# A change to a kernel

A Trainium2 kernel in Tile. Each change is traced through the code before it is run; then its result is given, and at the end why.

## The inputs

From the reference program:

~~~python
D_MODEL = 1024
BATCH = 1
SEQ = 256
DEPTH = 2
CTX_LEN = 256
GRID_W = 64
N_MIXERS = 2
D_FF = 4 * D_MODEL
S5_GROUP_CH = 16
S5_GROUPS = D_MODEL // S5_GROUP_CH
S5_STATE = 64
S5_DT_MIN = 1e-3
S5_DT_MAX = 1e-1
GDN_KEY_HEADS = 8
GDN_VALUE_HEADS = 16
GDN_HEAD_DIM = 128
GDN_QK_DIM = GDN_KEY_HEADS * GDN_HEAD_DIM
GDN_V_DIM = GDN_VALUE_HEADS * GDN_HEAD_DIM
GDN_CHUNK = 64
GDN_CONV = 5
GDN_IN_DIM = 2 * GDN_QK_DIM + 2 * GDN_V_DIM + 4 * GDN_VALUE_HEADS
N_S5_LAYERS = (DEPTH + 1) // 2
N_GDN_LAYERS = DEPTH // 2
NORM_EPS = 1e-6
kernel_name = 'hybrid_s5_gated_deltanet_dit'
~~~

The reference program's inputs, by name, type and shape:

~~~text
x: float32 [1, 256, 1024]
c: float32 [1, 1024]
ctx: float32 [1, 256, 1024]
c_ctx: float32 [1024]
ada_w: float32 [2, 1024, 6144]
ada_b: float32 [2, 6144]
norm1_w: float32 [2, 1024]
norm2_w: float32 [2, 1024]
mlp_w1: float32 [2, 1024, 4096]
mlp_w2: float32 [2, 4096, 1024]
s5_lam_re: float32 [1, 2, 64, 64]
s5_lam_im: float32 [1, 2, 64, 64]
s5_log_dt: float32 [1, 2, 64]
s5_b_re: float32 [1, 2, 64, 64, 16]
s5_b_im: float32 [1, 2, 64, 64, 16]
s5_c_re: float32 [1, 2, 64, 16, 64]
s5_c_im: float32 [1, 2, 64, 16, 64]
s5_d: float32 [1, 1024]
s5_w_glu: float32 [1, 1024, 2048]
gdn_w_in: float32 [1, 1024, 6208]
gdn_conv_w: float32 [1, 5, 4096]
gdn_a_log: float32 [1, 2, 16]
gdn_dt_bias: float32 [1, 2, 16]
gdn_onorm_w: float32 [1, 128]
gdn_w_out: float32 [1, 2048, 1024]
final_norm_w: float32 [1024]
~~~

## The kernel

This version passes the check below. Parts that the changes do not touch are left out, as marked.

~~~python
from contextlib import ExitStack
import numpy as np
import concourse.bass as bass
import concourse.tile as tile
from concourse import mybir
from concourse._compat import with_exitstack
F32 = mybir.dt.float32
F32R = mybir.dt.float32r
F16 = mybir.dt.float16
BF16 = mybir.dt.bfloat16
AF = mybir.ActivationFunctionType
OP = mybir.AluOpType
# ... lines 13 to 18 left out
        self.slots = {}
        self.slot = {}
# ... lines 21 to 150 left out
        self.gen, self.prio, self.after, self.eng = gen, prio, [a for a in after if a], eng
        self.end, self.ready, self.gate = None, 0.0, None
        self.held = False
def drive(clock, tasks, grain=0.25, until=None):
    live = [t for t in tasks if t.end is None]
    while live and not (until and all(t.end is not None for t in until)):
# ... lines 157 to 249 left out
    live = [[x[2] if len(x) > 2 else 0, x[1], x[0]] for x in gens]
    live = [[s * n, n, g] for s, n, g in live]
# ... lines 252 to 263 left out
class K:
    def __init__(self, ctx, tc, ins, outs):
        self.tc, self.nc, self.I, self.O = tc, Timed(tc), ins, outs
# ... lines 267 to 274 left out
        self.naux = 0
# ... lines 276 to 279 left out
    def bank(self, name, tag="bank", **kw):
        return self.ps.tile([128, 512], F32, name=name, tag=tag, **kw)
    def pin(self, ins):
        return self.tc.keep_in_program_order(ins)
# ... lines 284 to 316 left out
    def ada(self, l, b, pool):
        nc = self.nc
        acc = self.bank(f"ada{l}{b}", "ada", bufs=1)
# ... lines 320 to 342 left out
        tp = self.bank(f"adat{l}{b}", "aux", bufs=self.naux) if self.naux else self.bank(f"adat{l}{b}")
# ... lines 344 to 494 left out
    def s5_we(self, b):
# ... lines 496 to 498 left out
        eb = self.ebx[b] = self.bank("ebx", "hold", bufs=2)[:, 0:256].rearrange("p (k l d g) -> p k l d g", k=2, l=8, d=2)
# ... lines 500 to 516 left out
    def s5_in(self, b):
        nc = self.nc
        for d in range(2):
            Sin = []
            for q in range(2):
                yield from self.Sslots.take()
                tp = self.bank("sint")
# ... lines 524 to 533 left out
            xp = self.bank("xin")
# ... lines 535 to 571 left out
    def s5_k(self, p, late):
# ... lines 573 to 576 left out
        for e in range(2):
            b = 2 * p + e
            Vv, W0, C0 = self.Vt[b], self.W0[b], self.C0[b]
            sp = self.bank("strip")
# ... lines 581 to 603 left out
        for e in range(2):
            b = 2 * p + e
            yp = self.bank("yl")
# ... lines 607 to 642 left out
    def s5_u(self, pool):
# ... lines 644 to 653 left out
        mp = self.bank("mod5")
# ... lines 655 to 681 left out
    def s5_out(self, b, s):
# ... lines 683 to 689 left out
        yp = self.bank("yp", "hold", bufs=2)
# ... lines 691 to 743 left out
class K2(K):
    def wsplit(self, src, shape, eng):
        nc = self.nc
        raw = self.wraw.tile([128, 1024], F32, name="wraw", tag="wraw")
# ... lines 748 to 759 left out
    def gate_bcast(self, l, vec, streams, scale, gates, name, tag=None, pool=None):
        nc = self.nc
        b, h = divmod(vec, 2)
        row = (pool or gates).tile([128, 512], F32, name=name + "r", **(dict(tag="Hs" if pool is self.late else "hf", bufs=2) if pool else {}))
        nc.sync.dma_start(row, self.arow[l, b])
        out = {}
        for s in streams:
            sel = (C_SELX, C_SELC)[s]
            g = out[s] = gates.tile([128, 1024], F32, name=f"{name}{s}", **(dict(tag=name) if pool else {}))
            for jj in range(2):
                j = 2 * h + jj
                ps = self.bank("gb", tag or "aux", bufs=self.naux) if tag or self.naux else self.bank("gb")
                nc.tensor.matmul(ps, self.consts[32 * j:32 * j + 32, sel:sel + 128], row[32 * j:32 * j + 32], start=True, stop=True)
                nc.vector.tensor_scalar(g[:, jj * 512:jj * 512 + 512], ps, scale, None, op0=OP.mult)
        return out
# ... lines 775 to 785 left out
    def norm_tile(self, pool, xt, l, vec, sc, s, hh, hl, t):
# ... lines 787 to 794 left out
        for half in range(2):
            tp = self.bank("ntp", "aux", bufs=self.naux)
# ... lines 797 to 807 left out
            o = [h[:, t // 2, 4 * half:4 * half + 4, cs] for h in (hh, hl)]
# ... lines 809 to 813 left out
            raw = self.wraw.tile([128, 1024], F32, name="wraw", tag="wraw")
# ... lines 815 to 848 left out
    def glu(self, s, pool):
        nc = self.nc
        g1 = self.gate_bcast(0, 2, (1 - s,), 0.5, self.gl, "g1", pool=pool)[1 - s]
        yield
        for cg in range(4):
            ps = [self.bank("glu") for _ in range(2)]
# ... lines 855 to 876 left out
    def mlp(self, pool, hh, hl, xr, gate, order, done):
# ... lines 878 to 881 left out
        def second(g, h1):
            h1h, h1l = h1
            ws = self.stream.get(4)
            for t in order:
                for dh in range(2):
                    ps = self.bank("w2")
# ... lines 888 to 899 left out
        for g in range(8):
# ... lines 901 to 904 left out
            def first(ft, s):
                if ft not in banks:
                    banks[ft] = self.bank("w1")
                fs = slice(ft * 128, ft * 128 + 128)
                o = banks[ft] if s is None else banks[ft][:, 256 * s:256 * s + 256]
                for dt in range(8):
                    wh, wl = ws[dt // 2]
                    self.mm3(o, wh[:, dt % 2, fs], wl[:, dt % 2, fs], self.cols(hh, dt, s), self.cols(hl, dt, s), dt == 0, dt == 7)
# ... lines 913 to 930 left out
    def final(self, pool, xl):
# ... lines 932 to 936 left out
        for t in range(2):
            nc.scalar.activation(y[:, t], xl[t], AF.Square, accum_out=ss[:, t:t + 1])
        r = self.rpow(ss, 2, 1.0 / D)
        for t in range(2):
            nc.vector.scalar_tensor_tensor(y[:, t], xl[t], r[:, t:t + 1], fw, op0=OP.mult, op1=OP.mult)
            nc.sync.dma_start(self.O[t * 128:t * 128 + 128], y[:, t])
def s5_phase(ctx, k):
    nc = k.nc
    with ExitStack() as cs:
# ... lines 946 to 956 left out
        def ecs(b):
            p = k.bank("ecx")[:, 0:256]
# ... lines 959 to 969 left out
        VD = ()
        NV = 7
        we, ws, ins, V, Kk, outs = [], [], [], {}, {}, []
        k.early = E = k.pool(ce, "early", 1)
        k.ada_init(mid)
        lam = E.tile([128, 3, 64], F32, name="lam")
        nc.sync.dma_start(lam, k.I["lam"])
        nc.sync.dma_start(k.consts, k.I["consts"])
        ld = k.ada_load(0, 0, room)
        next(ld)
        k.sel = E.tile([128, 2, 320], F32, name="sel")
        nc.sync.dma_start(k.sel, k.I["sel"].rearrange("p a b c -> p a (b c)"))
        k.s5_wload(0)
        k.s5_vload(0, mid)
        nc.sync.dma_start(k.vecs, k.I["vecs"])
        s5d = mid.tile([128, 16], F32, name="s5d")
        nc.sync.dma_start(s5d, k.I["s5d"])
        for _ in range(3):
            next(ld)
        xg = k.s5_xn()
        for _ in range(8):
            next(xg)
        nc.gpsimd.memset(k.nsg[0:64], 1.0)
        nc.gpsimd.memset(k.nsg[64:128], -1.0)
        nc.gpsimd.tensor_tensor(k.dm, k.consts[:, C_MD:C_MD + 16].unsqueeze(1).to_broadcast([128, 16, 16]),
                                s5d.unsqueeze(2).to_broadcast([128, 16, 16]), op=OP.mult)
        k.s5_powers(lam)
        more = [(0, 1), (0, 2)]
        lds = T(seq(ld, *(k.ada_load(l, b) for l, b in more)), 0, [], "sync")
        a0 = T(k.ada(0, 0, mid), 0, [], "tensor")
        a1 = T(seq(*(k.ada(l, b, mid) for l, b in more)), 9, [a0], "tensor")
        xn = T(xg, 1, [], "vector")
        u = T(k.s5_u(mid), 2, [a0, xn], "vector")
        for b in range(8):
            we.append(T(k.s5_we(b), 2, we[-1:], "tensor"))
            ws.append(T(k.s5_w(b), 3, ws[-1:] + we[-1:], "vector"))
            ins.append(T(k.s5_in(b), 4, [ws[b], u] + ins[-2:-1], "tensor"))
        Ec = []
        for b in range(8):
            Ec.append(T(ecs(b), 1, Ec[-1:] + [V.get(b - 3)], "tensor"))
            if b >= NV:
                break
            V[b] = T(vgen(b), 5, [V.get(b - 1 - (b - 1 in VD)), Ec[b]], "gpsimd")
        k.Kslots = Slots(0)
        for p in range(NV // 2):
            Kk[p] = T(k.s5_k(p, mid), 7, [V[2 * p + 1], u, ws[2 * p + 1]], "tensor")
        rest = drive(k.clock, [lds, a0, a1, xn, u] + we + ws + ins + Ec + list(V.values()) + list(Kk.values()), until=ins + Ec)
        ce.close()
        k.late = k.pool(cs, "late", 1, reuse_waits="tile")
        k.yT = k.late.tile([128, 8, 512], F32, name="yT")
        k.ktp = k.pool(ck, "kt", 1, side="right", reuse_waits="tile")
        k.Kslots.free = NKT
        scan = [T(k.s5_scan(0, 31), 0, [], "vector"), T(k.s5_scan(31, 63), 0, [], "vector")]
        scan[0].after += ins
        scan[1].after = [scan[0]]
        for b in range(NV, 8):
            V[b] = T(vgen(b), 5, [V.get(b - 1 if b not in VD and b - 1 not in VD else b - 2), Ec[b]] if b not in VD else [Ec[b]], "vector" if b in VD else "gpsimd")
        for p in range(NV // 2, 4):
            Kk[p] = T(k.s5_k(p, mid), 2, [V[2 * p + 1]], "tensor")
        for b in range(8):
            outs.append(T(k.s5_out(b, 0), 1, [Kk[b // 2], scan[0]] + outs[-1:], "tensor"))
        rest = drive(k.clock, rest + scan + [V[b] for b in range(NV, 8)] + [Kk[p] for p in range(NV // 2, 4)] + outs,
                     until=outs + [a1, lds])
        ck.close()
        res = k.pool(ctx, "res", 1, side="right", reuse_waits="tile")
        xr = [res.tile([128, 1024], F32, name=f"xr{t}") for t in range(4)]
        for t in range(4):
            nc.sync.dma_start(xr[t], k.I["ctx" if t < 2 else "x"][t % 2 * 128:t % 2 * 128 + 128])
        cg = ctx.enter_context(ExitStack())
        k.glu_init(k.pool(cg, "glu", 1, side="right", reuse_waits="tile"), xr)
        blocks = [(k.I["w_glu"][cg, t], (2, 512)) for s in range(2) for cg in range(4) for t in range(4)]
        ld, sp = T(k.w_load(blocks), 0, [], "sync"), T(k.w_split(blocks), 0, [], "scalar")
        ys = [[], []]
        for b in range(8):
            ys[0].append(T(k.y_split(0, b), 0, [], "scalar"))
        for b in range(8):
            outs.append(T(k.s5_out(b, 1), 1, [Kk[b // 2], scan[1]] + outs[-1:], "tensor"))
            ys[1].append(T(k.y_split(1, b), 0, [outs[-1]], "scalar"))
        glu = T(k.glu(0, k.late), 4, [], "tensor")
        rest = drive(k.clock, rest + outs + ys[0] + ys[1] + [glu, ld, sp], until=ys[1] + [glu])
# ... lines 1050 to 1056 stand in the diff
    p = np.arange(128) % 64
    J, I = p[:, None], np.arange(64)[None, :]
    for d in range(2):
        c[:, M_INC + 64 * d:M_INC + 64 * d + 64] = np.where((I >= J, I <= J)[d], 0.0, NEG)
        a, b = (J, I) if d == 0 else (I, J)
        c[:, M_U + 64 * d:M_U + 64 * d + 64] = (I == J) | ((a % 2 == 0) & (b == a + 1))
        i, j = (J, I) if d == 0 else (I, J)
        for n, s in enumerate((2, 4, 8, 16, 32)):
            m = (i // (2 * s) == j // (2 * s)) & (i % (2 * s) >= s) & (j % (2 * s) < s)
            o = M_A + 64 * (5 * d + n)
            c[:, o:o + 64] = m | (I == J)
    c[:, M_ID:M_ID + 64] = I == J
    c[:, M_OFF:M_OFF + 64] = -1.0 * (I != J)
    r = np.arange(128)
    c[:, M_G] = np.where(r % 32 >= 16, 0.0, np.where(r < 64, -1.0, 1.0))
    c[:, M_G + 1] = (r % 32 < 16) & (r >= 64)
    return c
def host_layout2(i):
    out = host_weights(i)
    out["consts2"] = np.ascontiguousarray(host_consts2(), dtype=np.float32)
    return out
class K3(K2):
    def gdn_init(self, pool):
        nc, V, G = self.nc, self.nc.vector, self.nc.gpsimd
        P = self.g = pool
        c2 = self.c2 = P.tile([128, NCONST2], F32, name="c2")
        nc.sync.dma_start(c2, self.I["consts2"])
        self.cw = P.tile([128, 32, 5], F32, name="cw")
        nc.sync.dma_start(self.cw, self.I["conv"])
        self.onh = P.tile([128, 1], F32, name="on")
        nc.sync.dma_start(self.onh, self.I["onorm"])
        self.pp, self.npp = [], 0
        for n in range(2):
            t = P.tile([128, 524], F32, name=f"pp{n}")
            self.pin(G.memset(t, 0.0))
            self.pp.append(t)
        self.id16 = P.tile([128, 64], F16, name="id16")
        self.pin(G.tensor_copy(self.id16, c2[:, M_ID:M_ID + 64]))
        self.idm2 = P.tile([128, 128], F16, name="idm2")
        self.pin(G.tensor_scalar(self.idm2, self.ident, -2.0, None, op0=OP.mult))
        self.id1k = P.tile([128, 64], F32, name="id1k")
        self.pin(G.tensor_scalar(self.id1k, c2[:, M_ID:M_ID + 64], 1024.0, None, op0=OP.mult))
        V.tensor_scalar(self.cw, self.cw, 0.5, None, op0=OP.mult)
        V.tensor_scalar(self.onh, self.onh, 0.5, None, op0=OP.mult)
        self.nb, self.lo = [], []
        for n in range(2):
            for L, name in ((self.nb, "nb"), (self.lo, "lo")):
                L.append(P.tile([128, 8, 128], F16, name=f"{name}{n}"))
        self.cb = [self.bank(f"c{n}", f"c{n}", bufs=1) for n in range(NCH)]
        self.nhi, self.loeng = NHI, (G, V)
        self.wslot, self.hslot, self.wq = Slots(4), Slots(NHI), []
        self.pslot, self.cslot, self.fslot = Slots(NPR), Slots(2), Slots(2)
        self.oslot = [Slots(1) for _ in range(NCH)]
        self.v2 = []
        for x in range(NCH):
            self.v2.append([P.tile([128, 2, 128], F32, name=f"v2{x}{n}") for n in range(2)])
    def swapped(self, x, h, d, n):
        v = x[h, 1, d]
        ms = x.ap[1][0]
        return bass.AP(tensor=v.tensor, offset=v.offset, ap=[list(v.ap[0]), [2 * ms, 2], [-ms, 2], [1, n]])
    def gdn_gates(self, tmp, o):
        nc, V, G = self.nc, self.nc.vector, self.nc.gpsimd
        P, c2 = self.g, self.c2
        gc = tmp.tile([128, 2], F32, name="gc")
        nc.sync.dma_start(gc, self.I["gcol"])
        ps = o.pop("ps")
        room = iter(("ub0", "ub1", "ub0", "ub1", "ub0", "ub1", "N", "N"))
        def t():
            tag = next(room)
            return self.gw.tile([128, 512], F32, name="gt", tag=tag, bufs=2 if tag == "N" else NRB)
        gs, gm = c2[:, M_G:M_G + 1], c2[:, M_G + 1:M_G + 2]
        s, a, e = t(), t(), t()
        V.tensor_scalar(s, ps, gs, gc[:, 0:1], op0=OP.mult, op1=OP.add)
        self.pslot.give()
        V.scalar_tensor_tensor(a, s, -1.0, s, op0=OP.mult, op1=OP.max)
        nc.scalar.activation(e, a, AF.Exp, scale=-1.0)
        yield
        z, z2 = t(), t()
        q, r = a, t()
        V.tensor_scalar(z, e, 2.0, None, op0=OP.add)
        V.reciprocal(z, z)
        V.tensor_tensor(z, z, e, op=OP.mult)
        V.tensor_tensor(z2, z, z, op=OP.mult)
        yield
        V.tensor_scalar(r, z2, 2.0 / 15, None, op0=OP.mult)
        for k in (13, 11, 9, 7, 5, 3):
            V.scalar_tensor_tensor(r, r, 2.0 / k, z2, op0=OP.add, op1=OP.mult)
        yield
# ... lines 1145 to 1151 stand in the diff
        V.tensor_tensor(co, gs, ea, op=OP.subtract)
        lg = e
        V.tensor_scalar(lg, q, co, None, op0=OP.mult)
        GR = z2
        V.tensor_copy(GR[0:64], lg[0:64])
        m = z
        for d in range(2):
            r = slice(64 + 32 * d, 96 + 32 * d)
            G.memset(m[r], 1.0)
            G.memset(m[r, (0 if d == 0 else 63):512:64], 0.0)
            f = lambda x: x[r] if d == 0 else bass.AP(tensor=x.tensor, offset=x[r].offset + 511, ap=[list(x[r].ap[0]), [-1, 512]])
            V.tensor_tensor_scan(f(GR), f(m), f(lg), 0.0, op0=OP.mult, op1=OP.add)
        self.grd = self.dram.tile([2, 16, 512], F32, name="grd")
        for d in range(2):
            for h2 in range(2):
                r = 64 + 32 * d + h2
                dst = bass.AP(tensor=self.grd.tensor, offset=self.grd.offset + 8192 * d + 64 * h2, ap=[[1024, 8], [128, 8], [1, 64]])
                nc.sync.dma_start(dst, GR[r:r + 16:2].rearrange("p (c i) -> p c i", i=64))
        yield
        tp = self.tr("gtp")
        for b in range(4):
            nc.tensor.transpose(tp[:, b * 128:b * 128 + 128], GR[:, b * 128:b * 128 + 128], self.ident)
        lp = self.tr("glp")
        for k in range(8):
            for d in range(2):
                c = k if d == 0 else (3 - k if k < 4 else 11 - k)
                last = c * 64 + (63 if d == 0 else 0)
                o = k * 32 + d * 16
                nc.tensor.matmul(lp[:, o:o + 16], GR[64:128, last:last + 1].to_broadcast([64, 128]),
                                 self.ident[64:128, 64 + 32 * d:64 + 32 * d + 16], start=(k == 0 and d == 0), stop=(k == 7 and d == 1),
                                 skip_group_check=True)
        gt = t().rearrange("p (a b c d) -> p a b c d", a=4, b=2, c=2)
        V.tensor_copy(gt.rearrange("p a b c d -> p (a b c d)"), tp)
        gl = t()[:, 0:256].rearrange("p (a b c) -> p a b c", a=8, b=2)
        V.tensor_copy(gl.rearrange("p a b c -> p (a b c)"), lp[:, 0:256])
        self.gp = P.tile([128, 4, 2, 16], F32, name="gpn")
        V.tensor_tensor(self.gp, gt[:, :, 1, :, 0:16], gt[:, :, 0, :, 0:16], op=OP.subtract)
        self.egl = P.tile([128, 8, 2, 16], F32, name="egl")
        nc.scalar.activation(self.egl, gl, AF.Exp)
        gn = tmp.tile([128, 4, 2, 16], F32, name="gn")
        V.tensor_copy(gn, gt[:, :, 1, :, 0:16])
        self.egs = P.tile([128, 4, 2, 16], F32, name="egs")
        self.vsc = P.tile([128, 4, 2, 16], F32, name="vsc")
        pr = lambda x: x.rearrange("p (a b) h -> p a b h", a=2)
        glv = gl.rearrange("p (k e) d h -> p k e d h", e=2)
        for par in range(2):
            h = slice(64 * par, 64 * par + 64)
            for eo in range(2):
                d = eo ^ par
                src = lambda x: self.swapped(x, h, 1, 16) if d else pr(x[h, :, 0])
                V.tensor_copy(pr(self.egs[h, :, eo]), src(gn))
                V.tensor_tensor(pr(self.vsc[h, :, eo]), pr(glv[h, :, eo, d]), src(self.gp), op=OP.subtract)
        nc.scalar.activation(self.egs, self.egs, AF.Exp)
        nc.scalar.activation(self.vsc, self.vsc, AF.Exp)
        self.egs = self.egs.rearrange("p a b h -> p (a b) h")
        self.neg = P.tile([128, 8, 16], F32, name="neg")
        G.tensor_scalar(self.neg, self.egs, -1.0, None, op0=OP.mult)
        self.vsc = self.vsc.rearrange("p a b h -> p (a b) h")
        yield
    def gdn_proj(self, streams, out):
        while not self.wq:
            yield HOLD
        wh, wl = self.wq.pop(0)
        yield from self.pslot.take()
        ps = self.bank("proj", "pr", bufs=NPR)
        for n, s in enumerate(streams):
            o = ps if s is None else ps[:, 256 * s:256 * s + 256] if len(streams) > 1 else ps[:, 0:256]
            for dt in range(8):
                self.mm3(o, wh[:, dt], wl[:, dt], self.cols(self.hh, dt, s), self.cols(self.hl, dt, s), dt == 0, dt == 7)
                if dt == 7 and n == len(streams) - 1:
                    self.hslot.give()
                if dt % 2:
                    yield
        out["ps"] = ps
    def conv_silu(self, st, ct, lat_only, out):
        nc, V = self.nc, self.nc.vector
        yield from self.cslot.take()
        ps = st.pop("ps")
        pp = self.pp[self.npp % 2]
        self.npp += 1
# ... lines 1232 to 1237 left out
        if not lat_only:
            nc.scalar.copy(pp[:, 2:258], ps[:, 0:256])
        nc.scalar.copy(latv(pp), seg(ps[:, 0:256] if lat_only else ps[:, 256:512]))
        self.pslot.give()
        a, b = (260 if lat_only else 2), 522
        nc.scalar.activation(acc[:, a:b], pp[:, a:b], AF.Identity, scale=w(2))
        yield
        for k in (0, 1, 3, 4):
            V.scalar_tensor_tensor(acc[:, a:b], pp[:, a + k - 2:b + k - 2], w(k), acc[:, a:b], op0=OP.mult, op1=OP.add)
# ... lines 1247 to 1257 left out
    def tr(self, name):
        return self.bank(name, "t", bufs=NT)
    def post_qk(self, p, q, st, ps):
# ... lines 1261 to 1269 left out
        tp = self.tr("kp")
        for b in range(nb):
            nc.tensor.transpose(tp[:, b * 128:b * 128 + 128], fc[:, b * 128:b * 128 + 128], self.ident)
        kn = st[name + "n"] = W.tile([128, nb, 128], F32, name=name + "n", bufs=1 if q else NQK)
# ... lines 1274 to 1290 left out
        tp = self.tr("kTp")
        for b in range(nb):
            nc.tensor.transpose(self.placed(tp[:, b // 2 * 256:b // 2 * 256 + 256], b % 2), kn[:, b], self.ident)
        kt = st[name + "t"] = W.tile([128, 2 * nb, 64], F32, name=name + "t", bufs=NQK)
        nc.scalar.copy(kt.rearrange("p a b -> p (a b)"), tp[:, 0:nb * 128])
        yield
    def prep_kk(self, p, st):
# ... lines 1298 to 1300 left out
        kk = self.tr("kk")
# ... lines 1302 to 1314 left out
    def post_v(self, p, h2, st, ps):
# ... lines 1316 to 1320 left out
        vs = st["vs", h2] = W.tile([128, 4, 128], F32, name=f"vs{h2}", bufs=NRB)
        t = self.tr("vt")
# ... lines 1323 to 1336 left out
    def gdn_t(self, p, d, st):
        nc, V, G = self.nc, self.nc.vector, self.nc.gpsimd
        W, c2 = self.gw, self.c2
        tb = lambda name: self.bank(name, f"t{d}", bufs=1)
# ... lines 1341 to 1352 left out
        nc.scalar.activation(X, X, AF.Exp)
# ... lines 1354 to 1358 left out
        ibd = st["ibd", d] = W.tile([128, 2, 2, 64], F32, name=f"ibd{d}", bufs=NRB)
# ... lines 1360 to 1410 left out
        u = W.tile([128, 512], F32, name=f"ub{d}", bufs=NRB)
# ... lines 1412 to 1414 left out
    def gdn_chain(self, p, h2, st):
# ... lines 1416 to 1418 left out
        x = (2 * p + h2) % NCH
# ... lines 1420 to 1426 left out
        for n in range(8):
            cs = (n, 3 - n if n < 4 else 11 - n)
            rows = [slice(64 * (c % 2), 64 * (c % 2) + 64) for c in cs]
            ms, lat = MS[n], n >= 4
            if S is None:
                r0 = vs[:, ms]
            else:
                for d in range(2):
                    mm(ks[rows[d]], kt[:, cs[d]], S[:, d])
                r0 = new("r0", [128, 128])
                V.scalar_tensor_tensor(r0, ks, col(self.neg, n), vs[:, ms], op0=OP.mult, op1=OP.add)
                if lat:
                    for d in range(2):
                        mm(qs[rows[d]], qt[:, cs[d] - 4], S[:, d])
                yield
            for d in range(2):
                mm(vp[rows[d]], st["ub", d][rows[d], cs[d] // 2, h2], r0[rows[d]])
            if n < 7:
                v2 = self.v2[x][n % 2]
                for d in range(2):
                    nc.scalar.activation(v2[rows[d], d], vp[rows[d]], AF.Identity, scale=self.vsc[rows[d], n, hd:hd + 1])
            if n == 4:
                yield from self.oslot[x].take()
                oacc = st["o", h2] = new("oa", [128, 2, 128])
            if lat:
                oa = oacc[:, ms - 2]
                if n < 6:
                    nc.scalar.activation(oa, qs, AF.Identity, scale=col(self.egs, n))
                else:
                    V.scalar_tensor_tensor(oa, qs, col(self.egs, n), oa, op0=OP.mult, op1=OP.add)
                vn = new("vn", [128, 128])
                nc.scalar.copy(vn, vp)
            yield
            if n < 7:
                mm(kv, kn[:, ms], v2.rearrange("p d e -> p (d e)"))
                Sn = new("S", [128, 2, 128], 2)
                if S is None:
                    nc.scalar.copy(Sn.rearrange("p d e -> p (d e)"), kv)
                else:
                    for d in range(2):
                        V.scalar_tensor_tensor(Sn[:, d], S[:, d], self.egl[:, n, d, hd:hd + 1], kv[:, 128 * d:128 * d + 128],
                                               op0=OP.mult, op1=OP.add)
                S = Sn
                yield
            if lat:
                for d in range(2):
                    mm(op[rows[d]], st["ibd", d][rows[d], cs[d] // 2 - 2, h2], vn[rows[d]])
                V.tensor_tensor(oa, oa, op, op=OP.add)
                yield
    def gdn_read(self, p, st):
        nc, V = self.nc, self.nc.vector
        W = self.gw
        oss = W.tile([128, 2, 2], F32, name="oss")
        on = W.tile([128, 2, 2, 128], F32, name="onb", bufs=1)
        for h2 in range(2):
            for m in range(2):
                nc.scalar.activation(on[:, h2, m], st["o", h2][:, m], AF.Square, accum_out=oss[:, h2, m:m + 1])
        yield
        orr = self.rpow(oss.rearrange("p a b -> p (a b)"), 4, 1.0 / 128)
        yield
        for h2 in range(2):
            for m in range(2):
                nc.scalar.activation(on[:, h2, m], st["o", h2][:, m], AF.Identity, scale=orr[:, 2 * h2 + m:2 * h2 + m + 1])
            self.oslot[(2 * p + h2) % NCH].give()
        yield
        t = self.tr("ot")
        for m in range(2):
            for h2 in range(2):
                nc.tensor.transpose(self.placed(t[:, 256 * h2:256 * h2 + 256], m), on[:, h2, m], self.ident)
        for h2 in range(2):
            yo = W.tile([128, 256], F32, name="yo", bufs=1)
            V.scalar_tensor_tensor(yo, t[:, 256 * h2:256 * h2 + 256], self.onh, st["zs", h2], op0=OP.mult, op1=OP.mult)
            nc.sync.dma_start(self.od[2 * p + h2], yo)
        yield
    def placed(self, v, m):
        return bass.AP(tensor=v.tensor, offset=v.offset + 128 * m, ap=[list(v.ap[0]), [64 * (2 * (m ^ 1) + 1 - 2 * m), 2], [1, 64]])
    def gdn_out(self, h, rd):
        nc = self.nc
        yield from self.fslot.take()
        while not self.wq:
            yield HOLD
        wh, wl = self.wq.pop(0)
        if h == 0:
            self.wo = [self.tr("wo"), self.bank("wo", "t0", bufs=1), self.bank("wo", "t1", bufs=1), self.bank("wo", "pr", bufs=NPR)]
        o = self.gw.tile([128, 256], F32, name="of", tag="fc")
        nc.sync.dma_start(o, self.od[h])
        yield
        oh, ol = [self.gw.tile([128, 256], F32R, name=n, tag=t) for n, t in (("oh", "cacc"), ("ol", "cth"))]
        nc.scalar.copy(oh, o)
        nc.gpsimd.tensor_tensor(ol, o, oh.bitcast(F32), op=OP.subtract)
        yield
        for t in range(2):
            sl = slice(t * 128, t * 128 + 128)
            for dh in range(2):
                self.mm3(self.wo[2 * t + dh], oh[:, sl], ol[:, sl], wh[:, dh], wl[:, dh], h == 0, h == 15)
            if t:
                self.fslot.give()
                self.hslot.give()
            yield
    def gdn_result(self, pool, xl, gate):
        nc = self.nc
        for t in range(2):
            for dh in range(2):
                cs = slice(dh * 512, dh * 512 + 512)
                m = pool.tile([128, 512], F32, name="wom", bufs=2)
                nc.vector.tensor_tensor(m, self.wo[2 * t + dh], gate[:, cs], op=OP.mult)
                (nc.gpsimd if dh else nc.vector).tensor_tensor(xl[t][:, cs], xl[t][:, cs], m, op=OP.add)
    def gdn_zero(self):
        for t in self.nb + self.lo + [t for v in self.v2 for t in v]:
            self.pin(self.nc.gpsimd.memset(t, 0.0))
            yield
    def gdn_phase(self, tmp):
        full, lat = (None,), (1,)
        I, T = self.I, Task
        st, blocks, pj, tasks, o = [dict() for _ in range(8)], [], [], [], {}
        ago = lambda L, n: L[-n] if len(L) >= n else []
        tt, ch, rd, zz, fl, qq = [], [], [], [], [], []
        def proj(src, cols, prio, out):
            blocks.append((src, (8, 128)))
            pj.append(T(self.gdn_proj(cols, out), prio, pj[-1:], "tensor"))
            tasks.append(pj[-1])
            return pj[-1]
        def queries(p):
            x = {}
            j = proj(I["w_in"][p], lat, 4, x)
            qq.append(T(self.post_qk(p, 1, st[p], x), 3, [j] + ago(ch, NQK), "scalar"))
            tasks.append(qq[-1])
        def gates(p):
            zz.append([])
            for h2 in range(2):
                x = {}
                j = proj(I["w_in"][8 + 2 * p + h2], lat, 4, x)
                zz[p].append(T(self.post_z(p, h2, st[p], x), 3, [j] + ago(rd, 2), "scalar"))
            tasks.extend(zz[p])
        def read(p):
# ... lines 1562 to 1569 stand in the diff
            self.loeng = (self.nc.gpsimd,) * 2
            yield
        tasks.append(T(alone(), 0, [j], "gpsimd"))
        zero = T(self.gdn_zero(), 3, [j], "gpsimd")
        tasks += [g, zero]
        for p in range(8):
# ... lines 1576 to 1582 stand in the diff
            for h2 in range(2):
                x = {}
                j = proj(I["w_in"][32 + 2 * p + h2], full, 4, x)
                v.append(T(self.post_v(p, h2, st[p], x), 3, [j] + ago(ch, NRB), "scalar"))
            tt.append([T(self.gdn_t(p, d, st[p]), 1, [g, zero, kk] + ago(tt, 1)[d:d + 1] + ago(ch, NRB), "gpsimd") for d in range(2)])
            for h2 in range(2):
                fl.append(T(self.gdn_chain(p, h2, st[p]), 0, tt[p] + [v[h2]] + ([fl[-NCH]] if len(fl) >= NCH else []), "tensor"))
            ch.append(fl[-2:])
            tasks += [k, kk] + v + tt[p] + ch[p]
            if p >= LZ:
                if p > LZ:
                    gates(p - LZ)
                read(p - LZ)
        for p in range(8 - LZ, 8):
            gates(p)
            read(p)
        if "w_out" in I:
            blocks += [(I["w_out"][h], (2, 512)) for h in range(16)]
            wo = [pj[-1]]
            for h in range(16):
                wo.append(T(self.gdn_out(h, rd[h // 2]), 5, wo[-1:] + rd[h // 2] + tt[7], "tensor"))
            tasks += wo[1:]
        tasks += [T(self.w_load(blocks), 0, [], "sync"), T(self.w_split(blocks), 3, [], "scalar")]
        self.clock.base = max(self.clock.base, self.clock.tc.cur_priority + 1)
        drive(self.clock, tasks)
_CHIP = ["x", "ctx", "cc", "ada_w", "ada_b", "vecs", "lam", "bc", "s5d", "sel", "consts", "w_glu", "w1", "w2", "w_in", "w_gate",
         "gcol", "conv", "onorm", "w_out", "fnorm", "consts2"]
@with_exitstack
def tile_backbone(ctx, tc, *args):
    ins = dict(zip(_CHIP, args[:-1]))
    k = K3(ctx, tc, ins, args[-1])
    nc = k.nc
    I = ins
    xd = k.dram.tile([2, 128, 1024], F32, name="xd")
    k.wraw = k.pool(ctx, "wraw", 4, side="right")
    c0 = ctx.enter_context(ExitStack())
    xr, cg, rest = s5_phase(c0, k)
    k.stream = Stream(k, nc.vector)
    cp = ctx.enter_context(ExitStack())
    k.ps = cp.enter_context(k.tc.tile_pool(name="ps0", bufs=5, space=bass.MemoryType.PSUM, reuse_waits="tile"))
    k.naux = 2
    new = lambda c, name, bufs=1: k.pool(c, name, bufs, reuse_waits="tile")
    hp = new(ctx, "hp")
    hh, hl = hp.tile([128, 2, 8, 256], F32R, name="hh"), hp.tile([128, 2, 8, 256], F32R, name="hl")
    with ExitStack() as c2:
        wr = new(c2, "wr", 7)
        np_ = new(c2, "nrm")
        for g in range(9):
            k.stream.todo += [(I["w1"][0, g, t], (2, 512)) for t in range(4) if g < 8]
            k.stream.todo += [(I["w2"][0, g - 1, t], (1, 1024)) for t in range(4) if g > 0]
        sc = k.mod_cols(0, 4, 2)
        def norm(t):
            k.norm_tile(np_, xr[t], 0, 3, sc, 1 - t // 2, hh, hl, t)
            yield
        glu = Task(k.glu(1, np_), 4, [], "tensor")
        drive(k.clock, rest + [glu] + [Task(norm(t), 1, [glu] if t > 1 else [], "vector") for t in range(4)])
        cg.close()
        k.wr, k.nlo = wr, 7
        p = new(c2, "mlp")
        g2 = k.gate_bcast(0, 5, (1, 0), 1.0, p, "g2")
        k.filler = (x for b in range(3) for x in k.ada_steps(1, b, np_))
        sc1 = []
        def after(t):
            if not sc1:
                sc1.append(k.mod_cols(1, 1, 1))
            if t >= 2:
                nc.sync.dma_start(xd[t - 2], xr[t])
            k.norm_tile(np_, xr[t], 1, 0, sc1[0], 1 - t // 2, hh, hl, t)
        k.mlp(p, hh, hl, xr, [g2[1], g2[1], g2[0], g2[0]], (2, 3, 0, 1), after)
    c0.close()
    cp.close()
# ... lines 1654 to 1660 stand in the diff
        k.gdn_init(new(c2, "gp"))
        k.gw = new(c2, "gw", 2)
        k.gdn_phase(new(c2, "gt"))
    with ExitStack() as c2:
        k.wr, k.nlo = new(c2, "wr2", 8), 8
        p = new(c2, "res1")
        xl = [p.tile([128, 1024], F32, name=f"xl{t}") for t in range(2)]
        for t in range(2):
# ... lines 1669 to 1676 stand in the diff
        for t in range(2):
            k.norm_tile(np_, xl[t], 1, 3, sc, 0, hh, hl, t)
        pp = new(c2, "mlp1")
        for g in range(9):
            k.stream.todo += [(I["w1"][1, g, t], (2, 512)) for t in range(4) if g < 8]
            k.stream.todo += [(I["w2"][1, g - 1, t], (1, 1024)) for t in range(4) if g > 0]
        g4 = k.gate_bcast(1, 5, (0,), 1.0, pp, "g4")
        k.mlp(pp, hh, hl, xl, [g4[0], g4[0]], (0, 1), lambda t: None)
        k.final(p, xl)
_OUTS = [((1, 256, 1024), 'float32')]
def kernel(**inputs):
    import concourse.bacc as _bacc
    from concourse.bass_utils import run_bass_kernel_spmd as _run
    nc = _bacc.Bacc("TRN2", target_bir_lowering=False, num_devices=1)
    lay = host_layout(inputs)
    lay.update(host_layout2(inputs))
    arrays, args = {}, []
    for name in _CHIP:
        a = lay[name]
        arrays[f"in_{name}_dram"] = a
        args.append(nc.dram_tensor(f"in_{name}_dram", a.shape, mybir.dt.from_np(a.dtype), kind="ExternalInput").ap())
    args.append(nc.dram_tensor("out_0_dram", _OUTS[0][0], F32, kind="ExternalOutput").ap().rearrange("b s d -> (b s) d"))
    with tile.TileContext(nc, schedule_with_timeline_sim=True) as tc:
        tile_backbone(tc, *args)
    r = _run(nc, [arrays], core_ids=[0])
    return np.asarray(r.results[0]["out_0_dram"]).reshape(_OUTS[0][0])
~~~

## The check

Each version is built for the chip and then run in the instruction-level simulator with its race detector on. The run must end, and the outputs must be finite and agree with the reference within bounds. A version can fail by a data race, a semaphore race, a deadlock, NaN or inf, wrong values, a read of memory that it has not written, or a refusal by the build. The simulator fills memory that was never written with NaN and refuses most reads of bytes that still belong to an earlier tile. Tile gives a tile its slot at its first write; tiles of one tag take their slots in the order in which the code first writes them, while other ready work may be reordered; a deadlock over slots is found when the kernel is built.

## Change 1, to the kernel above

~~~diff
--- before.py
+++ after.py
@@ -1050,7 +1050,7 @@
     return xr, cg, rest
 NEG = -1e30
 M_INC, M_U, M_A, M_ID, M_OFF, M_G, NCONST2 = 0, 128, 256, 896, 960, 1024, 1026
-NPR, NT, NQK, NCH, NHI, NRB, LZ = 1, 2, 4, 3, 2, 3, 2
+NPR, NT, NQK, NCH, NHI, NRB, LZ = 2, 1, 4, 3, 2, 3, 2
 MS = (0, 1, 1, 0, 2, 3, 3, 2)
 def host_consts2():
     c = np.zeros((128, NCONST2), np.float32)
@@ -1145,7 +1145,7 @@
         V.scalar_tensor_tensor(q, r, 2.0, z, op0=OP.add, op1=OP.mult)
         V.scalar_tensor_tensor(q, s, 0.0, q, op0=OP.max, op1=OP.add)
         ea = tmp.tile([128, 1], F32, name="ea")
-        nc.scalar.activation(ea, gc[:, 1:2], AF.Exp)
+        self.pin(nc.scalar.activation(ea, gc[:, 1:2], AF.Exp))
         co = tmp.tile([128, 1], F32, name="co")
         V.tensor_scalar(ea, ea, 1.0, None, op0=OP.add)
         V.tensor_tensor(ea, ea, gm, op=OP.mult)
@@ -1562,8 +1562,6 @@
             rd.append([T(self.gdn_read(p, st[p]), 2, ch[p] + zz[p], "gpsimd")])
             tasks.extend(rd[p])
         queries(0)
-        gates(0)
-        queries(1)
         j = proj(I["w_gate"], (1, 0), 0, o)
         g = T(self.gdn_gates(tmp, o), 0, [j], "vector")
         def alone():
@@ -1576,7 +1574,9 @@
             x = {}
             j = proj(I["w_in"][24 + p], full, 4, x)
             k = T(self.post_qk(p, 0, st[p], x), 3, [j] + ago(ch, NQK), "scalar")
-            if p > 1:
+            if p == 0:
+                gates(0)
+            else:
                 queries(p)
             kk = T(self.prep_kk(p, st[p]), 3, [k, qq[p]] + ago(tt, 2), "tensor")
             v = []
@@ -1654,7 +1654,7 @@
     cp = ctx.enter_context(ExitStack())
     k.ps = cp.enter_context(k.tc.tile_pool(name="ps1", bufs=1, space=bass.MemoryType.PSUM, reuse_waits="tile"))
     k.filler = iter(())
-    k.hh, k.hl = hh, hl
+    k.hh, k.hl, k.naux = hh, hl, 2
     k.od = k.dram.tile([16, 128, 256], F32, name="od")
     with ExitStack() as c2:
         k.wr = new(c2, "wr")
@@ -1669,8 +1669,9 @@
             nc.sync.dma_start(xl[t], xd[t])
         with ExitStack() as c4:
             pp = new(c4, "wout")
-            k.gdn_result(pp, xl, k.gate_bcast(1, 2, (0,), 1.0, pp, "g3", "t")[0])
+            k.gdn_result(pp, xl, k.gate_bcast(1, 2, (0,), 1.0, pp, "g3", "t" if NT > 1 else "pr")[0])
         cp.close()
+        k.naux = 2
         k.ps = c2.enter_context(k.tc.tile_pool(name="ps2", bufs=6, space=bass.MemoryType.PSUM, reuse_waits="tile"))
         np_ = new(c2, "nrm1")
         sc = k.mod_cols(1, 4, 3)
~~~

### Trace

1. The hunks, in order.
 - Constants: NPR 1→2 and NT 2→1. This changes the buffer counts of PSUM tags "pr" and "t", and the size of `pslot`.
 - `gdn_gates`: the Exp that writes `ea` is pinned.
 - `gdn_phase`, first part: `gates(0)` and `queries(1)` leave the front.
 - `gdn_phase`, loop: `gates(0)` comes at p=0 and `queries(p)` from p=1.
 - ps1 setup: `k.naux = 2`.
 - `gate_bcast` for g3: its tag becomes "pr", since NT is 1.
 - After `cp.close()`: `k.naux = 2`.

2. Banks in ps1. Before: c0, c1, c2 are 3, t0 and t1 are 2, "t" 2, "pr" 1, making 8. After: 3 + 2 + 1 + 2 = 8. PSUM has 8 banks of 2 KiB per partition, and each `bank` is 512 fp32, exactly one. Space holds.

3. `naux` was already set by `k.naux = 2` for ps0, and no printed line changes it in between, so both new assignments keep the value. ps2 has 6 "bank" slots plus 2 "aux", again 8.

4. The pinned Exp reads `gc[:, 1:2]`, loaded by the DMA into `gc`, and writes `ea`, read next by Vector's add. The operands are unchanged and pinning only restricts order. It needs only that DMA and instructions traced ahead of it, so it waits on none of its own consumers.

5. Moved projections. The old order was q0, z(0,0), z(0,1), q1, gate, k0. The new one is q0, gate, k0, z(0,0), z(0,1), v(0,0), v(0,1), k1, q1. Does `kk` at p find `qq[p]`? At p=0 `queries(0)` has filled it. At p=1 `queries(1)` runs just before `kk`, and likewise at p=7. `read(0)` is called at p=2 and uses `zz[0]`, filled at p=0. `gates(1)` is first called at p=3, so the index in `zz` stays aligned. Each `blocks.append` goes with its `pj.append`, so weight order matches projection order.

6. `pslot` is built from NPR, so two projections may be outstanding, with two "pr" buffers behind them. `gdn_gates` gives its slot after reading `ps`; `conv_silu` does the same. Counts and buffers agree.

7. NT=1 in `gdn_gates`: `tp` is written by four transposes, then `lp` needs the same single slot, while `V.tensor_copy(gt..., tp)` is traced after lp's matmuls. Does this lock? The copy depends on `tp` and a "N" buffer, not on `lp`. It can be scheduled while lp's first matmul waits for the slot. `lp` follows once the copy has released `tp`, so this pair costs overlap only.

8. Other users of "t": kp, kTp, kk, vt, ot. In `post_qk`, kp is read on the way to `kn`, and kTp's transposes read `kn`. Some of the reading lines are left out. As printed, kp comes before kTp in its own dependency chain, which one slot can serve in sequence. `gdn_read` writes `ot`, and the two `yo` operations free it.

9. A longer holder is in `gdn_out`. At h=0: `self.wo = [self.tr("wo"), ... "t0", ... "t1", self.bank("wo", "pr", bufs=NPR)]`. `wo[0]` is the t=0, dh=0 accumulator. It is first written at h=0 and last written at h=15 (`h == 0, h == 15`), then read in `gdn_result`. So it owns a "t" slot from the first `gdn_out` to the end of the phase. With NT=2 a second slot was left for `ot`; with NT=1 none is left.

10. Can anything still need "t" after that first write? The task's dependencies are `wo[-1:] + rd[h // 2] + tt[7]`. For h=0 these are `pj[-1]`, `rd[0]` and `tt[7]`, not `ch[7]` or `rd[7]`. `rd[7]` waits for `ch[7] + zz[7]`, and `ch[7]` starts only after `tt[7]`. Each chain then runs eight steps, n=0..7, each with matmul and evacuation stages, and all but the last with a state update.

11. Could `pj[-1]` delay h=0 past `rd[7]`? `pj[-1]` is z(7,1). With two slots it needs z(6,1) evacuated. `post_z(6,·)` waits for `ago(rd, 2)`, with rd holding 0..5 at that call, so rd[4]. Nothing forces rd[7] first. `fslot` has two places and `hslot` is given back at each projection's last product, so the weights for h=0 can be split. Priority 5 is low, but the dependent chains leave TensorE gaps. The body of `drive` is left out, yet no printed dependency holds h=0 until pair 7 has been read, and the margin is two whole chains (h2 = 0 and 1 of p=7).

12. Follow the cycle. `wo[0]` gets the only "t" slot at its first matmul. `ot` of p=7 is a later tile of tag "t", so its first transpose waits for `wo[0]` to be released. That release follows `gdn_result`, which needs the h=15 matmul. That matmul needs `oh` and `ol`, from `o`, loaded by `nc.sync.dma_start(o, self.od[h])` with h=15. `od[15]` is written from `yo`, which reads `t[:, 256 * h2:...]`, the waiting `ot`. The loop closes: ot(7) → wo[0] release → h=15 → od[15] → ot(7). h=14 needs the same ot.

13. Is `wo[3]` on "pr" a similar problem? It holds one of two "pr" slots, and z(7,0) and z(7,1) use "pr" before it. Their evacuation by `post_z` waits for rd[5], which needs `ot`(5) on "t". If h=0 starts earlier, this is another arm of the same cycle.

14. `gate_bcast` for g3 now uses "pr" with `bufs=self.naux` = 2, equal to NPR. `wo[3]` holds one slot and the two `gb` tiles rotate through the other, each freed by its `tensor_scalar`. This avoids waiting on `wo[0]` after the phase, but does nothing for `gdn_read` within it.

15. Weighing: bank count, task order, `gates` temporaries and g3 hold. The single "t" slot kept by `wo[0]` while the last pairs' `ot` tiles still need it makes a slot cycle that no semaphore order can resolve. The forecast is a deadlock, found when the kernel is built. The remaining doubt is the unseen `drive`, which would have to trace rd[7] before the first output matmul.

Verdict before the run: it deadlocks (chance of passing: 10 in 100).

### Result

The version deadlocked.

~~~text
DeadlockException: Deadlock detected!
Tile ot_15854 (needed by I-15855, InstMatmult from kernel.py::125) is waiting for a slot of tag 't' of pool 'ps1' (bufs=1); all of that tag's slots are held by wo_15471.
Tile wraw_16287 (needed by I-16288, InstDMACopy from kernel.py::125) is waiting for a slot of tag 'wraw' (without tag= or offset=, a tile's tag is its name) of pool 'wraw' (bufs=4); all of that tag's slots are held by wraw_16230, wraw_16236, wraw_16242, wraw_16248.
If the tiles on a line above must be live at the same time, raise bufs= for their tag or give some of them another tag.
  line 1700, in kernel: with tile.TileContext(nc, schedule_with_timeline_sim=True) as tc:
~~~

## Trying a fix

Steps 9 and 12 found this: `wo_15471` is `wo[0]`, holding the one slot (`bufs=1`) of "t" that `ot_15854` awaits. The `wraw_16287` line, with four `wraw` holders, is likely downstream. Moving `wo[0]` to "pr" leaves "t" to `ot` and, afterwards, to g3's `gb`.

~~~diff
--- before.py
+++ after.py
@@ -1508,5 +1508,5 @@
         wh, wl = self.wq.pop(0)
         if h == 0:
-            self.wo = [self.tr("wo"), self.bank("wo", "t0", bufs=1), self.bank("wo", "t1", bufs=1), self.bank("wo", "pr", bufs=NPR)]
+            self.wo = [self.bank("wo", "pr", bufs=NPR), self.bank("wo", "t0", bufs=1), self.bank("wo", "t1", bufs=1), self.bank("wo", "pr", bufs=NPR)]
         o = self.gw.tile([128, 256], F32, name="of", tag="fc")
         nc.sync.dma_start(o, self.od[h])
@@ -1655,5 +1655,5 @@
     k.ps = cp.enter_context(k.tc.tile_pool(name="ps1", bufs=1, space=bass.MemoryType.PSUM, reuse_waits="tile"))
     k.filler = iter(())
-    k.hh, k.hl, k.naux = hh, hl, 2
+    k.hh, k.hl, k.naux = hh, hl, NT
     k.od = k.dram.tile([16, 128, 256], F32, name="od")
     with ExitStack() as c2:
@@ -1670,5 +1670,5 @@
         with ExitStack() as c4:
             pp = new(c4, "wout")
-            k.gdn_result(pp, xl, k.gate_bcast(1, 2, (0,), 1.0, pp, "g3", "t" if NT > 1 else "pr")[0])
+            k.gdn_result(pp, xl, k.gate_bcast(1, 2, (0,), 1.0, pp, "g3", "t")[0])
         cp.close()
         k.naux = 2
~~~

No projection follows `pj[-1]`, so `wo[0]` and `wo[3]` can own both "pr" slots, while `ot` keeps "t". Leaving g3 on "pr" would close a second cycle through `gdn_result`; its two `gb` tiles instead take the one "t" slot in turn, with `naux` equal to NT. The banks stay at 8. The risk is that `post_z` releases the last "pr" tiles late, or that a left-out line uses `naux` or exposes another fault. Chance of passing: 85 in 100.

The patched version passed the check.

The run confirms that the build ends and the outputs agree once `wo[0]` leaves "t"; the patched version was not run on a chip. The patch cures the fault for the check and keeps `NPR` at 2 and `NT` at 1. It gives up g3's move to "pr", and `wo[0]` and `wo[3]` together now need both last projections, z(7,0) and z(7,1), to have left "pr". The `naux` and g3 hunks were not tested alone, and the `wraw` reading rests on left-out lines.

## Why change 1 failed

A slot stays taken until its tile's last access, so a long accumulator must not hold the only slot that the producers of its later inputs need. The rule comes from the code and the message. Before the change `NT` was 2: `wo` kept one slot of "t" and `ot` used the other.

On a chip. The build stops while the instructions are being ordered, so no program exists and nothing reaches a chip.

On a chip. The build stops while the instructions are being ordered, so no program exists and nothing reaches a chip.

The trace in hindsight. The forecast was right, and steps 9 to 12 decided it. The result settles the doubt of step 11 about the unseen `drive`. The "`ot` of p=7" of step 12 is a guess about the pair, since the message gives only `ot_15854`; the cycle would hold for an earlier late pair too. Steps 8 and 11 rested partly on left-out lines, and step 4 on pin behaviour that is not shown. The second arm in step 13, `wo[3]` behind the last projections on "pr", was not reported; the patched version puts two accumulators on that tag and passes, because no accumulator holds "t" while `ot` needs it. The `wraw` line was not foreseen.

To carry over. When a change lowers the buffer count of a shared tag or adds a tile to it, find any tile on that tag that lives across many tasks, and check that a slot is left for every tile of the same tag that is still needed to produce its later inputs. Read the first accumulating task's dependency list to see whether it waits for all those producers. When the accumulator moves to another tag, repeat the check for every later tile of that tag.
